# A change to a kernel

A Trainium2 kernel in raw Bass. Each change is traced through the code before it is run; then its result is given, and at the end why.

## The inputs

From the reference program:

~~~python
D_MODEL = 1024
BATCH = 1
SEQ = 2048
DEPTH = 1
CHUNK = 64
N_MIXERS = 3
PLE_DIM = 256
D_FF = 4 * D_MODEL
NORM_EPS = 1e-6
SSM_GROUP = 16
SSM_GROUPS = D_MODEL // SSM_GROUP
SSM_STATE = 64
DT_MIN = 1e-3
DT_MAX = 1e-1
CONV_WIDTH = 3
FOX_HEAD_DIM = 64
FOX_HEADS = D_MODEL // FOX_HEAD_DIM
Q_BLOCK = 128
N_SSM_LAYERS = len(range(0, DEPTH, N_MIXERS))
N_CONV_LAYERS = len(range(1, DEPTH, N_MIXERS))
N_FOX_LAYERS = len(range(2, DEPTH, N_MIXERS))
D_MIX = D_MODEL
EPS = 1e-6
NEG = -1e30
ATT_HEAD_DIM = 64
D_ATT = D_MIX // 4
ATT_HEADS = D_ATT // ATT_HEAD_DIM
ATT_LEFT_CHUNKS = 8
ATT_BAND = (ATT_LEFT_CHUNKS + 1) * CHUNK
MAX_REL = 128
N_REL = 2 * MAX_REL + 1
D_ML = D_MIX // 2
ML_HEADS = 4
ML_HEAD_DIM = D_ML // ML_HEADS
ML_CONV = 4
D_CONV = D_MIX - D_ATT - D_ML
CONV_WIDTH_2 = 31
IN_SIZES = (D_ATT, D_ATT, D_ATT, D_ATT,
            D_ML, D_ML, D_ML, D_ML, D_ML,
            ML_HEADS, ML_HEADS,
            D_CONV, D_CONV, D_CONV)
def setup_inputs(seed=0):
    out = dict(first_inputs(seed))
    for name, value in second_inputs(seed + 1).items():
        if name != "x":
            out[name + "_2"] = value
    return out
def setup_inputs(seed=0):
    import zlib
    import numpy as np
    out = dict(_drawn_inputs(seed))
    spreads = {}
    factors = {'norm_ple': 2.747, 'ssm_lam_re': 8.0, 'ml_b_i_2': 5.173}
    for name, (base, spread) in spreads.items():
        noise = np.random.default_rng([zlib.crc32(name.encode()), seed]).standard_normal(out[name].shape)
        drawn = base * np.exp(spread * noise) if base else spread * noise
        out[name] = __import__('jax').numpy.asarray(drawn.astype(out[name].dtype))
    for name, factor in factors.items():
        out[name] = (out[name] * factor).astype(out[name].dtype)
    return out
~~~

## The kernel

This version passes the check below. Parts that the changes do not touch are left out, as marked.

~~~python
from contextlib import ExitStack
import concourse.bass as bass
from concourse import mybir
ALU = mybir.AluOpType
ACT = mybir.ActivationFunctionType
AX = mybir.AxisListType
F32 = mybir.dt.float32
F32R = mybir.dt.float32r
P = 128
SEQ = 2048
D = 1024
EPS = 1e-6
# ... lines 13 to 17 left out
def tools(nc, ctx):
# ... lines 19 to 23 left out
    def sb(name, shape, dt=F32):
        return ctx.enter_context(nc.sbuf_tensor(name, shape, dt))
    def ps(name, shape):
        return ctx.enter_context(nc.psum_tensor(name, shape, F32))
    def sem(name):
        held.append(nc.alloc_semaphore(name))
        return held[-1]
# ... lines 31 to 33 left out
NP = 32
# ... lines 35 to 38 left out
QS = 2
NS = NP // QS
TB4 = 4
HALF = NP // 2
# ... lines 43 to 49 left out
    sb, ps, sem = tools(nc, ctx)
# ... lines 51 to 408 left out
def s5_states(nc, env, d, ctx):
    sb, ps, sem = tools(nc, ctx)
    U, Win, aT, xs = env["U"], env["Win"], env["aT"], env["xs"]
    SC, SU = 8, NCH // 8
    t1 = sb("s5_t1", [P, 2, NP, SU])
# ... lines 414 to 499 left out
    sb, ps, sem = tools(nc, ctx)
# ... lines 501 to 600 left out
    sb, ps, sem = tools(nc, ctx)
# ... lines 602 to 634 left out
NB = 2
TB = SEQ // NB
KD = D // P
F_GROUPS, F_TILES = 8, 4
N_GLU, N_MLP, N_PLE, N_FM, N_TM = 2 * KD, F_GROUPS * 2 * F_TILES, KD + 2, 20, 14
TILE_MLP = N_GLU
TILE_PLE = TILE_MLP + N_MLP
TILE_FM = TILE_PLE + N_PLE
TILE_TM = TILE_FM + N_FM
N_TILE = TILE_TM + N_TM
JOB_STAT1 = N_GLU
JOB_MLP = JOB_STAT1 + 1
JOB_STAT2 = JOB_MLP + F_GROUPS * (F_TILES + KD)
# ... lines 648 to 651 left out
JOB_TM = JOB_GI + 2
TM_COLS = [256, 512, 512, 512]
# ... lines 654 to 659 stand in the diff
KINDS += ["tm"] * (TM_JOBS[0] + TM_JOBS[1]) + ["tm_sigmoid"] * TM_JOBS[2] + ["tm_silu"] * TM_JOBS[3]
BY_ACT = [k in ("c_b", "silu", "tm_sigmoid", "tm_silu") for k in KINDS]
before = lambda j, by_act: sum(b == by_act for b in BY_ACT[:j])
# ... lines 663 to 680 left out
GAIN_OF = [0, 1, 3]
XADD_OF = [0, KD * F_GROUPS, KD + KD * F_GROUPS]
N_XADD = KD + KD * F_GROUPS + KD
assert N_TILE % 2 == 0 and N_JOB % 4 == 0
def dense(nc, env, d, ctx):
    ctx.callback(env["held"].close)
    sb, ps, sem = tools(nc, ctx)
    ident, eps = env["ident"], env["eps"]
    halves = lambda v: v.rearrange("p (a b) -> p a b", a=2)
    X = sb("X", [P, KD, TB])
    x_at = nc.sbuf_base - KD * TB * 4
    Tt = sb("Tt", [P, KD, TB])
# ... lines 693 to 716 stand in the diff
    c_w, c_b = sb("d_cw", [P, 2, C_TAPS]), sb("d_cb", [P, 2])
    gains = sb("gains", [P, 4, KD])
    gwr = sb("gwr", [P, KD, 8])
    gwh, gwl = sb("gwh", [P, KD, 8], F32R), sb("gwl", [P, KD, 8], F32R)
    GH = [FH[:].rearrange("p a b -> p (a b)").rearrange("p (k n) -> p k n", k=KD), None]
    GL = [FL[:].rearrange("p a b -> p (a b)").rearrange("p (k n) -> p k n", k=KD), None]
# ... lines 723 to 735 stand in the diff
    half = lambda n: slice(n * (TB // 2), (n + 1) * (TB // 2))
    ph_done, pl_done, gh_done, gl_done, ones_set = sem("ph_done"), sem("pl_done"), sem("gh_done"), sem("gl_done"), sem("ones_set")
# ... lines 738 to 741 left out
    with nc.Block() as block:
        @block.sync
        def _(sp):
# ... lines 745 to 748 left out
            def load(w, tile, s, n):
                free, at = (w + 1, tile) if n == 0 else (sp.snap(w + 1), sp.snap(tile, min_val=0, max_val=N_TILE - 1))
# ... lines 751 to 755 left out
            for tb in range(NB):
                tok = tb * TB
                for s in range(2):
                    load(tb * N_TILE + 2 + s, 2 + s, s, 0)
                sp.dma_start(X[:], d["x_feat"][:, :, tok:tok + TB].rearrange("k p n -> p k n")).then_inc(ld_x, 16)
# ... lines 761 to 767 stand in the diff
                        load(tb * N_TILE + 2 * i + s, 2 * i + s, s, 1)
                if tb + 1 < NB:
                    for s in range(2):
                        load(tb * N_TILE + N_TILE + s, s, s, 0)
                    sp.wait_ge(job_done, N_JOB * tb + (JOB_TM + sum(TM_JOBS[:3])))
                    sp.dma_start(YR[:], d["y_hi"][:, :, tok + TB:tok + 2 * TB].rearrange("k p n -> p k n")).then_inc(ld_y, 16)
# ... lines 774 to 777 left out
                sp.wait_ge(job_done, N_JOB * tb + N_JOB)
        @block.scalar
# ... lines 780 to 786 stand in the diff
                act.wait_ge(raw_loaded[s], 16 * w2 + 16)
                act.copy(dst, WR[s][:]).then_inc(hi_done, 1)
            def whi(w2, s):
                hi(w2, s, WH[s][:])
            act.wait_ge(ld_g, 32)
            act.copy(gwh[:], gwr[:]).then_inc(gh_done, 1)
            for s in range(2):
                whi(0, s)
            for tb in range(NB):
                job0, w0 = tb * N_JOB, tb * (N_TILE // 2)
# ... lines 797 to 846 left out
                act.preload_act_table_set("natural_log_exp_and_others")
# ... lines 848 to 867 stand in the diff
                for i in range(2):
                    hi(w0 + (TILE_PLE + 2) // 2, i, FH[:, 2 + i])
                act.wait_ge(ld_p, 16 * tb + 16)
                for k in range(2):
                    act.copy(FH[:, k], Tt[:, k]).then_inc(ph_done, 1)
# ... lines 873 to 888 left out
                def store_rows(i):
                    ks = X_PARTS[i]
# ... lines 891 to 901 left out
                def take(j):
                    src, fn = ps4[slot_of(j)][:], ACT.Sigmoid if KINDS[j] in ("c_b", "tm_sigmoid") else ACT.Silu
# ... lines 904 to 915 left out
                def store(j):
# ... lines 917 to 928 left out
                    elif KINDS[j] == "gi":
                        n = j - GI_AT
                        dst, src = d["gi"][:, tb * TB + n * (TB // 2):tb * TB + (n + 1) * (TB // 2)], v[0:8, 0]
                    else:
                        g, n = group_of(j)
                        per = TB // TM_JOBS[g]
                        dst = d["tm"][tb * TB + n * per:tb * TB + (n + 1) * per, sum(TM_COLS[:g]):sum(TM_COLS[:g + 1])]
                        dst = dst.rearrange("(t p) n -> p t n", p=P)
                        src = flat(v[:]).rearrange("p (t n) -> p t n", n=TM_COLS[g])
# ... lines 938 to 969 left out
        def _(pool):
# ... lines 971 to 976 stand in the diff
                pool.wait_ge(hi_done, w + 1)
                pool.tensor_tensor(dst, raw, src.bitcast(F32), ALU.subtract).then_inc(raw_free, 1)
            def wlo(w, s):
                lo(w, s, WL[s][:], WH[s][:], WR[s][:])
            for s in range(2):
# ... lines 982 to 1002 stand in the diff
                    pool.wait_ge(ph_done, 2 * tb + k + 1)
                    pool.tensor_tensor(FL[:, k], Tt[:, k], FH[:, k].bitcast(F32), ALU.subtract).then_inc(pl_done, 1)
# ... lines 1005 to 1010 stand in the diff
                for i in range(N_TM):
                    g = 0 if i < 2 else (i + 2) // 4
                    c = (i if i < 2 else (i - 2) % 4) * P
                    lo(w0 + (TILE_TM + i), i % 2, GL[g % 2][:, :, c:c + P], GH[g % 2][:, :, c:c + P],
                       WR[i % 2][:].rearrange("p (k n) -> p k n", k=KD))
                if tb + 1 < NB:
                    for s in range(2):
                        wlo(w0 + (N_TILE + s), s)
                    for n in range(2):
                        for k in range(KD):
                            pool.wait_ge(yh_done, 16 * tb + 8 * n + k + 1)
                            pool.tensor_tensor(AL[:, k, half(n)], YR[:, k, half(n)], AH[:, k, half(n)].bitcast(F32),
                                               ALU.subtract).then_inc(yl_done, 1)
        @block.vector
        def _(dve):
# ... lines 1026 to 1032 stand in the diff
            dve.memset(mx_tail[:], 0.0).then_inc(mc, 1)
            dve.sem_inc(conv_out, 1)
# ... lines 1035 to 1037 left out
            dve.tensor_tensor(gains[:, 3], gains[:, 2], gains[:, 3], ALU.mult).then_inc(tails_set, 1)
            dve.wait_ge(tails_set, 2)
            for tb in range(NB):
                job0 = tb * N_JOB
                def mix(job, base, m, s):
# ... lines 1043 to 1049 left out
                    xm = X[:, bass.ds(m, 1), :].rearrange("p o (a n) -> p (o a) n", a=2)
# ... lines 1051 to 1056 left out
                def add_up(n, acc):
                    dve.wait_ge(sq_done, 32 * tb + (n + 1))
                    first = n % 8 == 0 if n < 16 else n < 18
                    if first:
                        dve.tensor_copy(acc, square_at(n)).then_inc(acc_done, 1)
                    else:
                        dve.wait_ge(acc_done, 32 * tb + n)
                        dve.tensor_tensor(acc, acc, square_at(n), ALU.add).then_inc(acc_done, 1)
                def lo_part(i, k):
# ... lines 1066 to 1071 stand in the diff
                def last_norms():
                    dve.wait_ge(r_done, 4 * tb + 3)
                    dve.wait_ge(acc_done, 32 * tb + 32)
                    dve.tensor_tensor(V[0][:], R1, R1, ALU.mult).then_inc(rr_done, 1)
                    dve.wait_ge(rr_done, 2 * tb + 1)
                    dve.wait_ge(job_done, job0 + (JOB_STAT3 + 2))
# ... lines 1078 to 1094 left out
                for k in range(KD - 2):
                    lo_part(0, k)
                for k in range(KD - 2, KD):
                    add_up(k, halves(RB[:]))
# ... lines 1099 to 1137 stand in the diff
                def convolve(j, i):
                    x, out, m0 = MX[:, i % 2], V[j % 2], MC_INC * 8 * tb + MC_INC * i + 1
                    tail = slice(TB, TB + M_TAPS - 1)
                    dve.wait_ge(mc, m0)
                    dve.wait_ge(conv_out, 8 * tb + (i + 1))
                    dve.tensor_tensor(halves(x[:, M_TAPS - 1:]), ps4[slot_of(j)][:], halves(RB[:]), ALU.mult).then_inc(copied, 1)
# ... lines 1144 to 1146 left out
                    for k in range(M_TAPS):
                        xk = halves(x[:, k:k + TB])
                        dve.wait_ge(mc, m0 + (k + 1))
                        if k == 0:
                            step = dve.tensor_scalar(out[:], xk, m_w[:, i, 0:1], m_b[:, i:i + 1], ALU.mult, ALU.add)
                        else:
                            step = dve.scalar_tensor_tensor(out[:], xk, m_w[:, i, k:k + 1], out[:], ALU.mult, ALU.add)
                        step.then_inc(conv_out if k == M_TAPS - 1 else mc, 1)
                    dve.tensor_copy(mx_tail[:, i], x[:, tail]).then_inc(mc, 1)
                def add_tap(n):
                    k, t = n // 2, n % 2
                    xk = CU[:, t, k:k + TB]
                    if k == 0:
                        dve.wait_ge(cu_done, CU_INC * tb + 3 * t + 3)
                        step = dve.tensor_scalar(CV[:, t], xk, c_w[:, t, 0:1], c_b[:, t:t + 1], ALU.mult, ALU.add)
                    else:
                        dve.wait_ge(tap, N_TAP * tb + (n - 1))
                        step = dve.scalar_tensor_tensor(CV[:, t], xk, c_w[:, t, k:k + 1], CV[:, t], ALU.mult, ALU.add)
                    step.then_inc(tap, 1)
                taps = 0
                for j in range(N_COPY):
                    if not BY_ACT[j]:
                        dve.wait_ge(job_done, job0 + (JOB_FM + j + 1))
                    src = ps4[slot_of(j)]
# ... lines 1171 to 1217 left out
        def _(pe):
# ... lines 1219 to 1228 left out
            def two_by_parts(jobs, k_tiles, ah, al, wait, between=None):
                for ks in (range(k_tiles - 1), (k_tiles - 1,)):
                    for q, (slot, wh, wl) in enumerate(jobs):
                        for n, t in enumerate(halves_of):
                            for k in ks:
                                if n == 0 and q == 0:
                                    wait(k)
                                for i, (l, r) in enumerate(((wh(k), ah[:, k, t]), (wh(k), al[:, k, t]), (wl(k), ah[:, k, t]))):
                                    last = pe.matmul(ps4[slot][:, n], l, r, start=(k == 0 and i == 0),
                                                     stop=(k == k_tiles - 1 and i == 2))
                        if k_tiles - 1 in ks:
                            last.then_inc(job_done, 1)
                    if between and k_tiles - 1 not in ks:
                        between()
# ... lines 1243 to 1260 left out
            def job(slot, k_tiles, wh, wl, ah, al):
                for n in range(2):
                    last = product(ps4[slot][:, n], k_tiles, lambda k: three(wh, wl, ah, al, k, half(n)))
                last.then_inc(job_done, 1)
            def tile(s, at=0):
                return (lambda k: WH[s][:, (at + k) * P:(at + k + 1) * P]), (lambda k: WL[s][:, (at + k) * P:(at + k + 1) * P])
            def stat(slot, count, acc=RB[:]):
                pe.wait_ge(acc_done, count)
# ... lines 1269 to 1274 stand in the diff
                pe.wait_ge(copied, N_BY_DVE * tb + 4)
                pe.wait_ge(gated, N_BY_ACT * tb + 1)
                for n in range(2):
                    for j in range(2):
                        if n == 0:
                            pe.wait_ge(raw_free, w0 + (j + 3))
# ... lines 1281 to 1289 left out
                with pe.Fori(1, N_GLU // 4) as b:
                    for j in range(4):
                        pe.wait_ge(raw_free, w0 + 4 * b + (j + 3))
                        pe.wait_ge(mix_done if j % 2 else sg_done, 16 * tb + 2 * b + (j // 2 + 1))
                        job(j, KD, *tile(j % 2), AH, AL)
# ... lines 1295 to 1300 stand in the diff
                        two_by_passes([((JOB_MLP + f) % 4, *tile(f % 2), lambda f=f: pe.wait_ge(raw_free, w1 + (3 + f)))
                                       for f in range(2)], KD, AH, AL,
                                      lambda k: pe.wait_ge(ah_done, 24 * tb + (k + 1)),
                                      lambda k: pe.wait_ge(al_done, 24 * tb + (k + 1)),
# ... lines 1305 to 1326 stand in the diff
                gate01 = [((JOB_PLE + 2 * m) % 4, *tile(m)) for m in range(2)]
                def gate_part(m, ks):
                    slot, wh, wl = gate01[m]
                    for n, t in enumerate(halves_of):
# ... lines 1331 to 1406 left out
A_HEADS, A_DIM = 4, 64
A_TILES = A_HEADS * A_DIM // P
QB = 128
N_QB = SEQ // QB
WIN = 512 + QB
# ... lines 1412 to 1429 left out
    sb, ps, sem = tools(nc, ctx)
    ident, eps, rows = env["ident"], env["eps"], env["rows"]
    env["weights"] = ExitStack()
    env["wh"] = wh = nc.alloc_sbuf_tensor_at("o_wh", [P, KD, D], F32R, offset=nc.sbuf_top)
    env["wl"] = wl = env["weights"].enter_context(nc.sbuf_tensor("o_wl", [P, KD, D], F32R, side="right"))
# ... lines 1435 to 1458 left out
    sq_done, ms_done, ln_done, r_done, qk_done, spare_free = (
        sem(f"at_{n}") for n in ("sq_done", "ms_done", "ln_done", "r_done", "qk_done", "spare_free"))
    corner_done = sem("at_corner_done")
    s_done, b_done, n_done, e_done, t_done, p_done, pv_done, rc_done, zr_done, m_done, may_add = (
        sem(f"at_{n}") for n in ("s_done", "b_done", "n_done", "e_done", "t_done", "p_done", "pv_done", "rc_done", "zr_done",
                                 "m_done", "may_add"))
# ... lines 1465 to 1576 left out
            def copy(u, g):
                act.wait_ge(t_done, 2 * u + g + 1)
                if u >= 2:
                    act.wait_ge(pv_done, u - 1)
                nb = n_keys(u)
                act.copy(pT[:, u % 2, g, 0:nb], t_ps[:, 0:nb * QB].rearrange("p (t n) -> p t n", n=QB)).then_inc(p_done, 1)
# ... lines 1583 to 1751 left out
MC = 128
N_MC = SEQ // MC
M_SCALE = float(P) ** -0.5
M_W = M_HEADS * P
CW = P + 1
LG = 2
N_MIXED = KD
N_AM = KD - C_TILES
OT = P
# ... lines 1761 to 1763 left out
        sb, ps, sem = tools(nc, ctx)
# ... lines 1765 to 1770 left out
        self.ld, self.a_done, self.v_done, self.st, self.turned, self.tok_done = (
            sem(f"m_{n}") for n in ("ld_gates", "a_done", "v_done", "st_rows", "turned", "tok_done"))
# ... lines 1773 to 1788 left out
        a_done, v_done = self.a_done, self.v_done
# ... lines 1790 to 1799 left out
        n, v_done = [0], self.v_done
# ... lines 1801 to 1855 left out
def mlstm_chunks(nc, env, d, ctx):
# ... lines 1857 to 1861 left out
    sb, ps, sem = tools(nc, ctx)
    ident, eps, rows = env["ident"], env["eps"], env["rows"]
    H, R = M_HEADS, rows.n
# ... lines 1865 to 1868 left out
    ks = sb("m_ks", [P, 2, H, LG * MC])
# ... lines 1870 to 1896 left out
    cols = lambda c: slice(c % LG * MC, (c % LG + 1) * MC)
    landed = lambda c: 16 * (c // (2 * LG) + 1)
    names = ("e w wcp qp dm s kt sd kw num upd c neg den rec h hm sq rn r h2 h3 x om").split()
    S = {n: sem(f"m_{n}_done") for n in names}
    (e_done, w_done, wcp_done, qp_done, dm_done, s_done, kt_done, sd_done, kw_done, num_done, upd_done, c_done,
     neg_done, den_done, rec_done, h_done, hm_done, sq_done, rn_done, r_done, h2_done, h3_done, x_done, om_done) = S.values()
# ... lines 1903 to 2130 left out
    sb, ps, sem = tools(nc, ctx)
    ident, wh, wl = env["ident"], env["wh"], env["wl"]
# ... lines 2133 to 2228 left out
def tiles(w, cols, k_tiles=None):
# ... lines 2230 to 2243 left out
    glu, w1, w2 = a["ssm_w_glu"][0], a["mlp_w1"][0], a["mlp_w2"][0]
# ... lines 2245 to 2249 left out
    for fg in range(F_GROUPS):
# ... lines 2251 to 2318 left out
~~~

## The check

Each version is built for the chip and then run in the instruction-level simulator with its race detector on. The run must end, and the outputs must be finite and agree with the reference within bounds. A version can fail by a data race, a semaphore race, a deadlock, NaN or inf, wrong values, a read of memory that it has not written, or a refusal by the build. The simulator fills memory that was never written with NaN and refuses most reads of bytes that still belong to an earlier tile.

## Change 1, to the kernel above

~~~diff
--- before.py
+++ after.py
@@ -654,6 +654,12 @@
 TM_JOBS = [2, 4, 4, 4]
 N_JOB = JOB_TM + sum(TM_JOBS)
 N_COPY = N_JOB - JOB_FM
+N_OPS, WB = 14, 2 * P
+OP1 = {"T1": 0, "B11": 1}
+OP2 = {"T2": 0, "T4": 1, "T3": 2, "B21": 3, "B22": 4}
+F_OPS, F_SQ, F_T = 9, 5, 8
+RIGHT = {1: ("W11", "B11"), 2: ("W12", "B21"), 3: ("S4", "B22"), 4: ("W22", "T4"), 5: ("S1", "T1"), 6: ("S2", "T2"), 7: ("S3", "T3")}
+W_MAIN, W_SUM = {"W11": 0, "W12": 1, "S3": 2, "W22": 3}, {"S1": 0, "S2": 1, "S4": 2}
 C_B, C_A, C_Z, A_Z, M_QK, A_QK = (slice(*v) for v in ((0, 2), (2, 4), (4, 6), (6, 8), (8, 16), (16, 20)))
 GI_AT, TM_AT = N_FM, N_FM + 2
 KINDS = ["c_b"] * 2 + ["c_a"] * 2 + ["silu"] * 4 + ["conv"] * 8 + ["copy"] * 4 + ["gi"] * 2
@@ -693,24 +699,36 @@
     t_at = nc.sbuf_base - KD * TB * 4
     AH, AL = env["AHL"][:, 0], env["AHL"][:, 1]
     FH, FL = sb("FH", [P, F_TILES, TB], F32R), sb("FL", [P, F_TILES, TB], F32R)
+    f_end = nc.sbuf_base
     YR = nc.alloc_sbuf_tensor_at("YR", [P, KD, TB], F32, offset=nc.sbuf_base - 2 * F_TILES * TB * 4)
     SQ0 = nc.alloc_sbuf_tensor_at("SQ0", [P, 2, TB], F32, offset=nc.sbuf_base - 2 * F_TILES * TB * 4)
+    sb("w_pad", [P, WB])
+    OPS_H = nc.alloc_sbuf_tensor_at("OPS_H", [P, N_OPS, TB // 2], F32R, offset=t_at)
+    OPS_L = nc.alloc_sbuf_tensor_at("OPS_L", [P, N_OPS, TB // 2], F32R, offset=t_at + N_OPS * TB * 2)
+    we_at = t_at + 2 * N_OPS * TB * 2
+    WE = nc.alloc_sbuf_tensor_at("WE", [P, 3 * WB], F32, offset=we_at)
+    WEH = nc.alloc_sbuf_tensor_at("WEH", [P, 3 * WB], F32R, offset=we_at + 3 * WB * 4)
+    WEL = nc.alloc_sbuf_tensor_at("WEL", [P, 3 * WB], F32R, offset=we_at + 6 * WB * 4)
+    assert we_at + 9 * WB * 4 == f_end + WB * 4
     WR = [sb(f"WR{i}", [P, TB]) for i in range(2)]
     WH = [sb(f"WH{i}", [P, TB], F32R) for i in range(2)]
     WL = [sb(f"WL{i}", [P, TB], F32R) for i in range(2)]
-    SG = [sb(f"SG{i}", [P, 2, TB // 2]) for i in range(2)]
-    V = [sb(f"V{i}", [P, 2, TB // 2]) for i in range(2)]
+    VS = sb("VS", [P, 4 * TB])
+    TV = [VS[:, TB + i * (TB + TB // 2):TB + (i + 1) * (TB + TB // 2)] for i in range(2)]
+    V = [halves(TV[i][:, TB // 2:]) for i in range(2)]
+    SG = [halves(VS[:, 0:TB]), VS[:, TB:4 * TB].rearrange("p (a b) -> p a b", a=2)[:, :, 0:TB // 2]]
     RB = sb("RB", [P, TB])
     ones = sb("ones_d", [P, P])
     cv_n, cu_n = 2 * TB * 4, -(-2 * (C_TAPS - 1 + TB) * 4 // 32) * 32
     CU = nc.alloc_sbuf_tensor_at("CU", [P, 2, C_TAPS - 1 + TB], F32, offset=x_at)
     CV = nc.alloc_sbuf_tensor_at("CV", [P, 2, TB], F32, offset=x_at + cu_n)
     MX = nc.alloc_sbuf_tensor_at("MX", [P, 2, M_TAPS - 1 + TB], F32, offset=x_at + cv_n + cu_n)
+    gained_at = lambda k: Tt[:, 4 + k % 2]
     R1 = halves(Tt[:, 0])
     X_PARTS = (slice(0, 3), slice(3, KD))
     assert cu_n <= 3 * TB * 4
     RB1, RB2 = Tt[:, KD - 2], Tt[:, KD - 1]
-    square_at = lambda n: halves(SQ0[:, n % 2]) if n < 8 else V[n % 2][:] if n < 16 else halves(Tt[:, 2 + n % 2])
+    square_at = lambda n: halves(SQ0[:, n % 2]) if n < 8 else (SG[0], V[1])[n % 2] if n < 16 else halves(Tt[:, 2 + n % 2])
     ple = lambda F, m: (lambda k: F[:, 2 + m // 4, (2 * (m % 4) + k) * P:(2 * (m % 4) + k + 1) * P])
     cu_tail, mx_tail = sb("cu_tail", [P, 2, C_TAPS - 1]), sb("mx_tail", [P, 8, M_TAPS - 1])
     m_w, m_b = sb("d_mw", [P, 8, M_TAPS]), sb("d_mb", [P, 8])
@@ -723,13 +741,22 @@
     GH[1] = nc.alloc_sbuf_tensor_at("TH", [P, KD, 512], F32R, offset=t_at)[:]
     GL[1] = nc.alloc_sbuf_tensor_at("TL", [P, KD, 512], F32R, offset=t_at + KD * 512 * 4)[:]
     ps4 = [ps(f"ps_job{i}", [P, 2, TB // 2]) for i in range(4)]
-    print("DENSE", nc.sbuf_base, nc.sbuf_top)
     raw_loaded = [sem("raw_loaded0"), sem("raw_loaded1")]
     hi_done, raw_free = sem("w_hi_done"), sem("w_raw_free")
     job_done, sg_done, mix_done, xadd = sem("job_done"), sem("sg_done"), sem("mix_done"), sem("x_added")
     sq_done, acc_done, ln_done, r_done = sem("sq_done"), sem("acc_done"), sem("ln_done"), sem("r_done")
-    ah_done, al_done, xfin = sem("ah_done"), sem("al_done"), sem("x_final")
+    t_done, ah_done, al_done, xfin = sem("t_done"), sem("ah_done"), sem("al_done"), sem("x_final")
     relu_done, v_done, fh_done, fl_done = sem("relu_done"), sem("v_done"), sem("fh_done"), sem("fl_done")
+    tt_done, ws_done, weh_done, wel_done = sem("tt_done"), sem("ws_done"), sem("weh_done"), sem("wel_done")
+    p_done = {p: sem(f"p{p}_done") for p in (1, 2, 3, 5, 6, 7)}
+    p_read = {p: sem(f"p{p}_read") for p in (1, 2, 3, 5, 6, 7)}
+    x1_done, xu_done, u3_done, own_done = (sem(n) for n in ("x1_done", "xu_done", "u3_done", "own_done"))
+    C1, U2, U3 = (TV[0][:, i * (TB // 2):(i + 1) * (TB // 2)] for i in range(3))
+    def op_at(name, i):
+        return 2 * i + OP1[name] if name in OP1 else 4 + 5 * i + OP2[name]
+    def bank(p, q):
+        slot, n = {1: (1 + q % 2, 0), 5: (1, 1), 6: (3, 0), 3: (3, 1), 2: (2, 1), 7: (0, 0), 4: (0, 1)}[p]
+        return ps4[slot][:, n]
     ld_x, ld_y, ld_p, ld_g = sem("ld_x"), sem("ld_y"), sem("ld_p"), sem("ld_gains")
     yh_done, yl_done, scaled, rs_done = sem("yh_done"), sem("yl_done"), sem("scaled"), sem("rs_done")
     rsT = sb("rsT", [P, TB // P])
@@ -761,7 +788,7 @@
                 with sp.Fori(2, TILE_PLE // 2 + 1) as i:
                     for s in range(2):
                         load(tb * N_TILE + 2 * i + s, 2 * i + s, s, 1)
-                sp.wait_ge(al_done, 24 * tb + 10)
+                sp.wait_ge(job_done, N_JOB * tb + JOB_STAT2)
                 sp.dma_start(Tt[:, 0:2], d["p_feat"][:, :, tok:tok + TB].rearrange("k p n -> p k n")).then_inc(ld_p, 16)
                 with sp.Fori(TILE_PLE // 2 + 1, N_TILE // 2) as i:
                     for s in range(2):
@@ -780,7 +807,6 @@
         def _(act):
             act.sem_inc(sg_done, 2)
             act.sem_inc(gated, 1)
-            act.sem_inc(fh_done, 2)
             for s in range(2):
                 act.sem_inc(st_out[s], 16)
             def hi(w2, s, dst):
@@ -848,20 +874,76 @@
                 inverse_rms(JOB_STAT1, 1, halves(RB[:]))
                 def group(fg, last):
                     w1 = w0 + fg * F_TILES + TILE_MLP // 2
-                    for f in range(F_TILES):
-                        n = 32 * tb + 4 * fg + f
-                        act.wait_ge(job_done, job0 + fg * (F_TILES + KD) + (JOB_MLP + f + 1))
-                        whi(w1 + (f // 2 + 1), f % 2)
-                        act.wait_ge(relu_done, n + 1)
-                        act.activation(halves(FH[:, f]), SG[f % 2][:], ACT.Square).then_inc(fh_done, 1)
-                    if last:
-                        act.wait_ge(fl_done, 32 * tb + (4 * F_GROUPS + 2))
-                    for m2 in range(F_TILES):
-                        act.wait_ge(job_done, job0 + fg * (F_TILES + KD) + (JOB_MLP + F_TILES + 2 * m2 + 2))
-                        whi(w1 + (F_TILES + m2) // 2 + 1, m2 % 2)
-                        for k in (2 * m2, 2 * m2 + 1) if last else ():
+                    g = fg + F_GROUPS * tb
+                    jobs = job0 + fg * (F_TILES + KD)
+                    def hi_op(i, name, src):
+                        act.copy(OPS_H[:, op_at(name, i)], src).then_inc(fh_done, 1)
+                    def hi_main(q):
+                        act.wait_ge(ws_done, 16 * g + 4 * (q + 1))
+                        whi(w1 + (F_TILES + q) // 2, q % 2)
+                    def hi_sums(q):
+                        act.wait_ge(ws_done, 16 * g + 4 * (q + 1))
+                        act.wait_ge(p_done[3], 4 * g + q + 1)
+                        act.copy(WEH[:], WE[:]).then_inc(weh_done, 1)
+                    def first_product(q):
+                        act.wait_ge(p_done[1], 4 * g + q + 1)
+                        if q == 0:
+                            act.wait_ge(fl_done, F_OPS * g + (2 + 4))
+                        elif q == 1:
+                            act.wait_ge(own_done, g + 1)
+                        else:
+                            act.wait_ge(p_read[6], 4 * g + q)
+                            act.wait_ge(x1_done, 3 * g + q - 1)
+                        act.copy(C1, bank(1, q)).then_inc(p_read[1], 1)
+                    def squared(q):
+                        for k in (2 * q, 2 * q + 1) if last else ():
                             squares(8 + k, k, KD * F_GROUPS + k + 1)
                             hi_part(1, k)
+                    for f in range(2):
+                        act.wait_ge(job_done, jobs + (JOB_MLP + f + 1))
+                        whi(w1 + 1, f)
+                        act.wait_ge(tt_done, F_T * g + f + 1)
+                        act.copy(OPS_H[:, 2 * f:2 * f + 2].rearrange("p a b -> p (a b)"), TV[f][:, 0:TB]).then_inc(fh_done, 1)
+                    act.wait_ge(job_done, jobs + (JOB_MLP + 3))
+                    hi_main(0)
+                    hi_sums(0)
+                    act.wait_ge(v_done, F_SQ * g + 3)
+                    act.copy(OPS_H[:, 7:9], SG[0][:]).then_inc(fh_done, 1)
+                    act.wait_ge(tt_done, F_T * g + 5)
+                    act.copy(OPS_H[:, 4:7].rearrange("p a b -> p (a b)"), TV[0]).then_inc(fh_done, 1)
+                    act.wait_ge(job_done, jobs + (JOB_MLP + 4))
+                    hi_main(1)
+                    act.wait_ge(tt_done, F_T * g + 6)
+                    hi_op(1, "T2", TV[1][:, 0:TB // 2])
+                    act.wait_ge(v_done, F_SQ * g + 4)
+                    hi_op(1, "B22", SG[0][:, 1])
+                    first_product(0)
+                    act.wait_ge(tt_done, F_T * g + 7)
+                    hi_op(1, "T3", V[1][:, 1])
+                    act.wait_ge(v_done, F_SQ * g + 5)
+                    hi_op(1, "B21", SG[0][:, 0])
+                    act.wait_ge(tt_done, F_T * g + 8)
+                    hi_op(1, "T4", V[1][:, 0])
+                    first_product(1)
+                    hi_sums(1)
+                    act.wait_ge(job_done, jobs + (JOB_MLP + F_TILES + 2))
+                    hi_main(2)
+                    if last:
+                        act.wait_ge(fl_done, 2 + F_OPS * F_GROUPS * (tb + 1))
+                    squared(0)
+                    hi_sums(2)
+                    act.wait_ge(job_done, jobs + (JOB_MLP + F_TILES + 4))
+                    hi_main(3)
+                    first_product(2)
+                    squared(1)
+                    hi_sums(3)
+                    act.wait_ge(job_done, jobs + (JOB_MLP + F_TILES + 6))
+                    whi(w1 + F_TILES, 0)
+                    first_product(3)
+                    squared(2)
+                    act.wait_ge(job_done, jobs + (JOB_MLP + F_TILES + 8))
+                    whi(w1 + F_TILES, 1)
+                    squared(3)
                 with act.Fori(0, F_GROUPS - 1) as fg:
                     group(fg, False)
                 group(F_GROUPS - 1, True)
@@ -971,6 +1053,7 @@
             pool.memset(ones[:], 1.0 / D).then_inc(ones_set, 1)
             pool.sem_inc(raw_free, 2)
             pool.sem_inc(fl_done, 2)
+            pool.sem_inc(wel_done, 1)
             pool.wait_ge(gh_done, 1)
             pool.tensor_tensor(gwl[:], gwr[:], gwh[:].bitcast(F32), ALU.subtract).then_inc(gl_done, 1)
             def lo(w, s, dst, src, raw):
@@ -982,21 +1065,63 @@
                 wlo(s, s)
             for tb in range(NB):
                 w0 = tb * N_TILE
+                def lo_part(k):
+                    pool.wait_ge(ah_done, 24 * tb + (16 + k + 1))
+                    pool.wait_ge(t_done, 8 * tb + (k + 1))
+                    pool.tensor_tensor(AL[:, k], gained_at(k), AH[:, k].bitcast(F32), ALU.subtract).then_inc(al_done, 1)
                 with pool.Fori(0, N_GLU // 2) as b:
                     for s in range(2):
                         wlo(w0 + 2 * b + (s + 2), s)
-                def group(fg, last):
+                def group(fg):
                     w1 = w0 + fg * (2 * F_TILES) + TILE_MLP
-                    for f in range(F_TILES):
-                        wlo(w1 + (f + 2), f % 2)
-                        pool.wait_ge(fh_done, 32 * tb + 4 * fg + (f + 3))
-                        pool.wait_ge(v_done, 32 * tb + 4 * fg + (f + 3))
-                        pool.tensor_tensor(halves(FL[:, f]), V[f % 2][:], halves(FH[:, f]).bitcast(F32), ALU.subtract).then_inc(fl_done, 1)
-                    for m2 in range(F_TILES):
-                        wlo(w1 + (F_TILES + m2 + 2), m2 % 2)
-                with pool.Fori(0, F_GROUPS - 1) as fg:
-                    group(fg, False)
-                group(F_GROUPS - 1, True)
+                    g = fg + F_GROUPS * tb
+                    def lo_ops(n, at, src):
+                        pool.wait_ge(fh_done, F_OPS * g + n)
+                        pool.tensor_tensor(OPS_L[:, at], src, OPS_H[:, at].bitcast(F32), ALU.subtract).then_inc(fl_done, 1)
+                    def lo_op(n, name, src):
+                        lo_ops(n, op_at(name, 1), src)
+                    def lo_sums(q):
+                        pool.wait_ge(weh_done, 4 * g + q + 1)
+                        pool.tensor_tensor(WEL[:], WE[:], WEH[:].bitcast(F32), ALU.subtract).then_inc(wel_done, 1)
+                    rows = lambda v: v.rearrange("p (a b) -> p a b", b=TB // 2)
+                    for f in range(2):
+                        wlo(w1 + (f + 2), f)
+                        lo_ops(f + 1, slice(2 * f, 2 * f + 2), rows(TV[f][:, 0:TB]))
+                    wlo(w1 + F_TILES, 0)
+                    lo_sums(0)
+                    lo_ops(3, slice(7, 9), SG[0][:])
+                    lo_ops(4, slice(4, 7), rows(TV[0]))
+                    wlo(w1 + (F_TILES + 1), 1)
+                    lo_op(5, "T2", TV[1][:, 0:TB // 2])
+                    lo_op(6, "B22", SG[0][:, 1])
+                    lo_op(7, "T3", V[1][:, 1])
+                    lo_op(8, "B21", SG[0][:, 0])
+                    lo_op(9, "T4", V[1][:, 0])
+                    def add_c1(q):
+                        pool.wait_ge(p_read[1], 4 * g + q + 1)
+                        pool.wait_ge(xadd, N_XADD * tb + KD * fg + (KD + 2))
+                        xm = X[:, 2 * q, half(0)]
+                        pool.tensor_tensor(xm, xm, C1, ALU.add).then_inc(x1_done, 1)
+                    def add_u2(q):
+                        pool.wait_ge(p_read[6], 4 * g + q + 1)
+                        pool.wait_ge(p_read[5], 4 * g + q + 1)
+                        xm = X[:, 2 * q, half(1)]
+                        pool.tensor_tensor(xm, xm, U2, ALU.add).then_inc(xu_done, 1)
+                    lo_sums(1)
+                    add_c1(1)
+                    wlo(w1 + (F_TILES + 2), 0)
+                    add_u2(1)
+                    lo_sums(2)
+                    add_c1(2)
+                    wlo(w1 + (F_TILES + 3), 1)
+                    add_u2(2)
+                    lo_sums(3)
+                    wlo(w1 + 2 * F_TILES, 0)
+                    add_c1(3)
+                    add_u2(3)
+                    wlo(w1 + (2 * F_TILES + 1), 1)
+                with pool.Fori(0, F_GROUPS) as fg:
+                    group(fg)
                 for i in range(2):
                     lo(w0 + (TILE_PLE + 2 + i), i, FL[:, 2 + i], FH[:, 2 + i], WR[i][:])
                 for k in range(2):
@@ -1005,6 +1130,8 @@
                 with pool.Fori(0, KD // 2) as b:
                     for s in range(2):
                         wlo(w0 + 2 * b + (TILE_PLE + 4 + s), s)
+                for k in range(KD):
+                    lo_part(k)
                 with pool.Fori(0, N_FM // 2 - 1) as b:
                     for s in range(2):
                         wlo(w0 + 2 * b + (TILE_FM + s + 2), s)
@@ -1026,7 +1153,6 @@
             dve.memset(V[0][:, 0, 0:1], 0.0).then_inc(mix_done, 2)
             dve.memset(V[0][:, 0, 1:2], 0.0).then_inc(xadd, 2)
             dve.sem_inc(gsc_done, 2)
-            dve.sem_inc(v_done, 2)
             dve.memset(V[0][:, 0, 3:4], 0.0).then_inc(copied, 4)
             dve.wait_ge(copied, 4)
             dve.memset(cu_tail[:], 0.0).then_inc(tails_set, 1)
@@ -1066,6 +1192,11 @@
                     dve.wait_ge(ah_done, 24 * tb + (8 * i + k + 1))
                     dve.scalar_tensor_tensor(AL[:, k], X[:, k], gains[:, GAIN_OF[i], k:k + 1], AH[:, k].bitcast(F32),
                                              ALU.mult, ALU.subtract).then_inc(al_done, 1)
+                def gained(k):
+                    dve.wait_ge(xadd, N_XADD * tb + (2 + XADD_OF[2] + k + 1))
+                    if k >= 2:
+                        dve.wait_ge(al_done, 24 * tb + (16 + k - 1))
+                    dve.tensor_scalar(gained_at(k), X[:, k], gains[:, GAIN_OF[2], k:k + 1], None, ALU.mult).then_inc(t_done, 1)
                 def last_sums(k):
                     for n, acc in ((16 + 2 * k, RB1), (17 + 2 * k, RB2)):
                         add_up(n, halves(acc))
@@ -1099,39 +1230,168 @@
                 for k in range(KD - 2, KD):
                     lo_part(0, k)
                 def group(fg, last):
-                    for f in range(F_TILES):
-                        n = 32 * tb + 4 * fg + f
-                        dve.wait_ge(r_done, 4 * tb + 1)
-                        dve.wait_ge(job_done, job0 + fg * (F_TILES + KD) + (JOB_MLP + f + 1))
-                        dve.wait_ge(fh_done, n + 1)
-                        dve.wait_ge(v_done, n + 1)
-                        dve.scalar_tensor_tensor(SG[f % 2][:], ps4[(JOB_MLP + f) % 4][:], 0.0, halves(RB[:]),
+                    g = fg + F_GROUPS * tb
+                    jobs = job0 + fg * (F_TILES + KD)
+                    w1 = tb * (N_TILE // 2) + fg * F_TILES + TILE_MLP // 2
+                    n1, n2 = (slice(i, i + 1) for i in range(2))
+                    def relu_square(f, dst, ns, n):
+                        dve.wait_ge(job_done, jobs + (JOB_MLP + f + 1))
+                        dve.scalar_tensor_tensor(dst[:, ns], ps4[(JOB_MLP + f) % 4][:, ns], 0.0, halves(RB[:])[:, ns],
                                                  ALU.max, ALU.mult).then_inc(relu_done, 1)
-                        dve.wait_ge(relu_done, n + 1)
-                        dve.wait_ge(fl_done, n + 1)
-                        dve.tensor_tensor(V[f % 2][:], SG[f % 2][:], SG[f % 2][:], ALU.mult).then_inc(v_done, 1)
+                        dve.wait_ge(relu_done, F_SQ * g + n)
+                        dve.tensor_tensor(dst[:, ns], dst[:, ns], dst[:, ns], ALU.mult).then_inc(v_done, 1)
+                        dve.wait_ge(v_done, F_SQ * g + n)
+                    def second_t2(i):
+                        dve.wait_ge(fl_done, F_OPS * g + (2 + i + 1))
+                        t1 = TV[i][:, 0:TB // 2]
+                        dve.tensor_tensor(t1, SG[0][:, 1], t1, ALU.subtract).then_inc(tt_done, 1)
+                    def second_t3(i):
+                        dve.tensor_tensor(V[i][:, 1], SG[0][:, 1], V[i][:, 1], ALU.subtract).then_inc(tt_done, 1)
+                    def second_t4(i):
+                        dve.wait_ge(tt_done, F_T * g + 3 + 3 * i)
+                        dve.tensor_tensor(V[i][:, 0], SG[0][:, 0], TV[i][:, 0:TB // 2], ALU.subtract).then_inc(tt_done, 1)
+                    def weight_sums(q):
+                        w, n = WR[q % 2], 16 * g + 4 * q
+                        part = lambda i: slice(i * WB, (i + 1) * WB)
+                        dve.wait_ge(raw_loaded[q % 2], 16 * (w1 + (F_TILES + q) // 2) + 16)
+                        dve.wait_ge(wel_done, 4 * g + q + 1)
+                        dve.tensor_tensor(WE[:, part(0)], w[:, part(2)], w[:, part(3)], ALU.add).then_inc(ws_done, 1)
+                        dve.wait_ge(ws_done, n + 1)
+                        dve.tensor_tensor(WE[:, part(1)], WE[:, part(0)], w[:, part(0)], ALU.subtract).then_inc(ws_done, 1)
+                        dve.tensor_tensor(w[:, part(2)], w[:, part(0)], w[:, part(2)], ALU.subtract).then_inc(ws_done, 1)
+                        dve.wait_ge(ws_done, n + 2)
+                        dve.tensor_tensor(WE[:, part(2)], w[:, part(1)], WE[:, part(1)], ALU.subtract).then_inc(ws_done, 1)
+                    def x_half(q, m, n):
+                        return X[:, 2 * q + m, half(n)]
+                    def done(p, q):
+                        dve.wait_ge(p_done[p], 4 * g + q + (2 if p == 3 else 1))
+                    def fifth(q):
+                        done(5, q)
+                        for m in range(2):
+                            xm = x_half(q, m, 1)
+                            step = dve.tensor_tensor(xm, xm, bank(5, q), ALU.add)
+                        step.then_inc(p_read[5], 1)
+                    def sixth(q):
+                        done(6, q)
+                        dve.wait_ge(p_read[1], 4 * g + q + 1)
+                        if q > 1:
+                            dve.wait_ge(xu_done, 3 * g + q - 1)
+                        dve.tensor_tensor(U2, C1, bank(6, q), ALU.add).then_inc(p_read[6], 1)
+                    def seventh(q):
+                        done(7, q)
+                        dve.wait_ge(p_read[6], 4 * g + q + 1)
+                        dve.tensor_tensor(U3, U2, bank(7, q), ALU.add).then_inc(p_read[7], 1)
+                        dve.wait_ge(p_read[7], 4 * g + q + 1)
+                        dve.wait_ge(p_read[5], 4 * g + q + 1)
+                        xm = x_half(q, 1, 1)
+                        dve.tensor_tensor(xm, xm, U3, ALU.add)
+                        xm = x_half(q, 1, 0)
+                        dve.tensor_tensor(xm, xm, U3, ALU.add).then_inc(u3_done, 1)
+                    def own_adds():
+                        dve.wait_ge(p_read[5], 4 * g + 1)
+                        dve.wait_ge(p_read[6], 4 * g + 1)
+                        for v, n in ((C1, 0), (U2, 1)):
+                            xm = x_half(0, 0, n)
+                            step = dve.tensor_tensor(xm, xm, v, ALU.add)
+                        step.then_inc(own_done, 1)
+                    def third(q):
+                        done(3, q)
+                        if q:
+                            dve.wait_ge(xu_done, 3 * g + q)
+                        else:
+                            dve.wait_ge(own_done, g + 1)
+                        xm = x_half(q, 0, 1)
+                        dve.tensor_tensor(xm, xm, bank(3, q), ALU.add).then_inc(p_read[3], 1)
+                    def second(q):
+                        done(2, q)
+                        if q:
+                            dve.wait_ge(x1_done, 3 * g + q)
+                        xm = x_half(q, 0, 0)
+                        dve.tensor_tensor(xm, xm, bank(2, q), ALU.add).then_inc(p_read[2], 1)
+                    def fourth(q):
+                        dve.wait_ge(job_done, jobs + (JOB_MLP + F_TILES + 2 * q + 2))
+                        dve.wait_ge(u3_done, 4 * g + q + 1)
+                        xm = x_half(q, 1, 0)
+                        dve.tensor_tensor(xm, xm, bank(4, q), ALU.add).then_inc(xadd, 2)
+                    def sums(q, i):
+                        if last:
+                            add_up(8 + 2 * q + i, halves(RB[:]))
+                    def lows(k):
+                        if last:
+                            lo_part(1, k)
+                    dve.wait_ge(r_done, 4 * tb + 1)
+                    dve.wait_ge(fl_done, F_OPS * g + 2)
+                    for f in range(2):
+                        relu_square(f, V[f], slice(0, 2), f + 1)
+                        dve.tensor_tensor(TV[f][:, 0:TB // 2], V[f][:, 1], V[f][:, 0], ALU.subtract).then_inc(tt_done, 1)
+                    weight_sums(0)
+                    relu_square(2, SG[0], slice(0, 2), 3)
+                    second_t2(0)
+                    second_t3(0)
+                    second_t4(0)
+                    weight_sums(1)
+                    dve.wait_ge(fl_done, F_OPS * g + (2 + 3))
+                    relu_square(3, SG[0], n2, 4)
+                    second_t2(1)
+                    second_t3(1)
+                    relu_square(3, SG[0], n1, 5)
+                    fifth(0)
+                    second_t4(1)
                     if last:
                         dve.wait_ge(al_done, 24 * tb + 8)
-                    for m in range(KD):
-                        dve.wait_ge(job_done, job0 + fg * (F_TILES + KD) + (JOB_MLP + F_TILES + m + 1))
-                        xm = halves(X[:, m])
-                        dve.tensor_tensor(xm, xm, ps4[(JOB_MLP + F_TILES + m) % 4][:], ALU.add).then_inc(xadd, 1)
-                        if last:
-                            add_up(8 + m, halves(RB[:]))
-                            lo_part(1, m)
+                    sixth(0)
+                    own_adds()
+                    seventh(0)
+                    third(0)
+                    second(0)
+                    fourth(0)
+                    fifth(1)
+                    weight_sums(2)
+                    sixth(1)
+                    sums(0, 0)
+                    seventh(1)
+                    third(1)
+                    second(1)
+                    sums(0, 1)
+                    fourth(1)
+                    fifth(2)
+                    weight_sums(3)
+                    sixth(2)
+                    sums(1, 0)
+                    seventh(2)
+                    third(2)
+                    second(2)
+                    sums(1, 1)
+                    fourth(2)
+                    fifth(3)
+                    sixth(3)
+                    sums(2, 0)
+                    seventh(3)
+                    third(3)
+                    second(3)
+                    sums(2, 1)
+                    fourth(3)
+                    for k in range(KD - 2):
+                        lows(k)
+                    sums(3, 0)
+                    sums(3, 1)
+                    lows(KD - 2)
+                    lows(KD - 1)
                 with dve.Fori(0, F_GROUPS - 1) as fg:
                     group(fg, False)
                 group(F_GROUPS - 1, True)
                 for m in range(KD):
+                    if m == KD - 1:
+                        for k in range(2):
+                            gained(k)
                     scale_gate(m)
                     if m and m < KD - 1:
                         last_sums(m - 1)
                     mix(JOB_PLE, KD, m, m % 2)
-                for k in range(KD - 1):
-                    lo_part(2, k)
                 for k in (KD - 2, KD - 1):
                     last_sums(k)
-                lo_part(2, KD - 1)
+                for k in range(2, KD):
+                    gained(k)
                 last_norms()
                 def slot_free(j):
                     dve.wait_ge(st_out[j % 2], 16 * N_STORE * tb + 16 * ((j - FIRST_V) // 2 + 1))
@@ -1269,6 +1529,7 @@
                 for n in range(2):
                     last = pe.matmul(ps4[slot][:, n], ones[:], acc[:, n * (TB // 2):(n + 1) * (TB // 2)], start=True, stop=True)
                 last.then_inc(job_done, 1)
+            pe.sem_inc(p_done[3], 1)
             pe.wait_ge(ones_set, 1)
             for tb in range(NB):
                 w0 = tb * N_TILE
@@ -1295,6 +1556,60 @@
                 def group(fg, first):
                     w1 = w0 + fg * (2 * F_TILES) + TILE_MLP
                     x1 = N_XADD * tb + KD * fg
+                    g = fg + F_GROUPS * tb
+                    def product_of(p, q, ks=(0, 1)):
+                        w, b = RIGHT[p]
+                        s, at = (q % 2, W_MAIN[w]) if w in W_MAIN else (None, W_SUM[w])
+                        wh, wl = (WEH, WEL) if s is None else (WH[s], WL[s])
+                        for i in ks:
+                            cols, op = slice((2 * at + i) * P, (2 * at + i + 1) * P), op_at(b, i)
+                            for n, (l, r) in enumerate(((wh, OPS_H), (wh, OPS_L), (wl, OPS_H))):
+                                last = pe.matmul(bank(p, q), l[:, cols], r[:, op], start=(i == 0 and n == 0), stop=(i == 1 and n == 2))
+                        if 1 in ks:
+                            last.then_inc(job_done, 2) if p == 4 else last.then_inc(p_done[p], 1)
+                    def operands(n):
+                        if n:
+                            pe.wait_ge(fl_done, F_OPS * g + (2 + n))
+                    def product1(q):
+                        pe.wait_ge(raw_free, w1 + (F_TILES + q + 3))
+                        if q == 0:
+                            pe.wait_ge(relu_done, F_SQ * g + 3)
+                            operands(2)
+                        elif q > 1:
+                            pe.wait_ge(p_read[1], 4 * g + q - 1)
+                        product_of(1, q)
+                    def product5(q):
+                        pe.wait_ge(wel_done, 4 * g + q + 2)
+                        if q:
+                            pe.wait_ge(p_read[5], 4 * g + q)
+                        product_of(5, q)
+                    def product2(q, ks=(0, 1), n=0):
+                        operands(n)
+                        if q:
+                            pe.wait_ge(p_read[2], 4 * g + q)
+                        product_of(2, q, ks)
+                    def product6(q, ks=(0, 1), n=0):
+                        operands(n)
+                        if q:
+                            pe.wait_ge(p_read[6], 4 * g + q)
+                        product_of(6, q, ks)
+                    def product3(q, n=0):
+                        operands(n)
+                        if q:
+                            pe.wait_ge(p_read[3], 4 * g + q)
+                        product_of(3, q)
+                    def product7(q, n=0):
+                        operands(n)
+                        if q:
+                            pe.wait_ge(p_read[7], 4 * g + q)
+                        else:
+                            pe.wait_ge(relu_done, F_SQ * g + 5)
+                        product_of(7, q)
+                    def product4(q, n=0):
+                        operands(n)
+                        if q:
+                            pe.wait_ge(xadd, x1 + (KD + 2 + 2 * q))
+                        product_of(4, q)
                     if first:
                         pe.wait_ge(mix_done, 16 * tb + (KD - 1 + 2))
                         pe.wait_ge(sg_done, 16 * tb + (KD + 2))
@@ -1305,22 +1620,36 @@
                                       lambda: stat(JOB_STAT1 % 4, 32 * tb + 8))
                     for f in range(2 if first else 0, F_TILES):
                         pe.wait_ge(raw_free, w1 + (f + 3))
-                        pe.wait_ge(xadd, x1 + (f + 5 + 2))
+                        pe.wait_ge(xadd, x1 + ((6 if f == 0 else KD) + 2))
+                        if f == 0:
+                            pe.wait_ge(p_read[5], 4 * g)
                         if (JOB_MLP + f) % 4 == JOB_STAT1 % 4:
                             pe.wait_ge(r_done, 4 * tb + 1)
                         job((JOB_MLP + f) % 4, KD, *tile(f % 2), AH, AL)
-                    pe.wait_ge(raw_free, w1 + (F_TILES + 3))
-                    pe.wait_ge(relu_done, 32 * tb + 4 * fg + 2)
-                    two_by_parts([((JOB_MLP + F_TILES + m) % 4, *tile(0, m * F_TILES)) for m in range(2)], F_TILES, FH, FL,
-                                 lambda k: pe.wait_ge(fl_done, 32 * tb + 4 * fg + (k + 1 + 2)))
-                    for m in range(2, KD):
-                        if m % 2 == 0:
-                            pe.wait_ge(raw_free, w1 + (F_TILES + m // 2 + 3))
-                        if m < 4:
-                            pe.wait_ge(relu_done, 32 * tb + 4 * fg + (m + 1))
-                        else:
-                            pe.wait_ge(xadd, x1 + (KD + m - 3 + 2))
-                        job((JOB_MLP + F_TILES + m) % 4, F_TILES, *tile(m // 2 % 2, m % 2 * F_TILES), FH, FL)
+                    product1(0)
+                    product5(0)
+                    product2(0, (0,), 3)
+                    product6(0, (0,), 4)
+                    product1(1)
+                    product6(0, (1,), 5)
+                    product3(0, 6)
+                    product7(0, 7)
+                    product2(0, (1,), 8)
+                    product4(0, 9)
+                    product2(1)
+                    product5(1)
+                    product6(1)
+                    product3(1)
+                    product7(1)
+                    product4(1)
+                    for q in (2, 3):
+                        product1(q)
+                        product5(q)
+                        product6(q)
+                        product3(q)
+                        product7(q)
+                        product2(q)
+                        product4(q)
                 group(0, True)
                 with pe.Fori(1, F_GROUPS) as fg:
                     group(fg, False)
~~~

### Trace

1. Hunks in order.
- Constants: `N_OPS`, `WB`, and the tables `OP1`, `OP2`, `RIGHT`, `W_MAIN`, `W_SUM`.
- Buffers: `OPS_H/L` and `WE/WEH/WEL` laid over `Tt`, `FH`, `FL` and a new `w_pad`. `VS` replaces `SG` and `V`. `gained_at` is Tt 4/5, and `square_at` uses SG[0]/V[1] for n 8..15.
- Semaphores: `t_done`, `tt_done`, `ws_done`, `weh_done`, `wel_done`, `p_done`, `p_read`, x/u/own. `bank()` maps the products to PSUM.
- SP: the p_feat load waits on `job_done`.
- ACT: the seed of `fh_done` goes and the group is new.
- Pool: `wel_done` is seeded, the group is new, `lo_part` moves here.
- DVE: the seed of `v_done` goes, the group is new, `gained` replaces `lo_part(2, ..)`.
- PE: `p_done[3]` is seeded and there are seven products per pair of output tiles.

2. Bytes. Tt is 32768, FH 16384, FL 16384: 65536 from `t_at`. OPS_H and OPS_L take 14*512*4 = 28672 each, ending at 57344. The three WE tensors take 3072 each, ending at 66560 = 65536 + 1024, which `w_pad` supplies; the assert holds. VS is 16 KiB, equal to the old SG plus V. Growth is 1 KiB.

3. Is VS cut without overlap? SG[0] is floats 0:1024, TV[0] 1024:2560, TV[1] 2560:4096. V[0] is 1536:2560 and V[1] 3072:4096. SG[1] takes 1024:1536 and 2560:3072, outside both V. In the group, C1 is 1024:1536, U2 is V[0][:,0], U3 is V[0][:,1].

4. Algebra. A weight tile holds m0 k0..3, then m1 k0..3, so parts 0..3 are W11, W12, W21, W22. `weight_sums` yields S1=W21+W22, S2=S1-W11, S3=W11-W21 (in place), S4=W12-S2. Operands: T1=B12-B11, T2=B22-T1, T3=B22-B12, T4=B21-T2. Outputs are P1+P2; P1+P6+P5+P3; P1+P6+P7+P4; P1+P6+P7+P5. This is the Winograd form, and the reversed sign of T4 suits the addition of P4. The indices agree: TV[0] is T2,T4,T3 into 4:7; SG[0] is B21,B22 into 7:9; i=1 uses 9..13.

5. Banks. JOB_MLP = 17, so f=0..3 use slots 1,2,3,0. product1(0) waits `F_SQ * g + 3`, so slots 1, 2, 3 are read. product7 waits count 5, covering both halves of slot 0, before product4. The start of product2(0,(0,)) clears bank (2,1), while product1(1) uses (2,0). The Trainium skill's page on PSUM makes the cleared region one 2 KiB bank, so the split accumulation survives. ACT reading (1,0) beside DVE reading (1,1) is likewise two banks.

6. Reuse of banks. product1(2) waits `p_read[1]` 4g+1 and product1(3) waits 4g+2. Products 5, 6, 3, 7, 2 wait their own reads; product4(q) waits xadd 8fg+10+2q. xadd after the GLU stage is 10, so this is the current group's fourth(q-1). The next group's f=0 writes slot 1: xadd 8fg+8 means six adds of the previous group, hence P1(2) is read, and `p_read[5]` 4g covers P5(3). f=1..3 wait all eight adds.

7. Operand counts. Per group fh_done and fl_done gain 9, v_done and relu_done 5, tt_done 8. Old seeds survive only in fl_done (2), matched by `2 + n`. product2 first part waits 3 (B21 of i=0), product6 waits 4 then 5, product3 waits 6, product7 7, product2 8, product4 9. Each names the right copy in ACT's order. Can DVE overwrite an operand before Pool reads it? `second_t2(i)` waits fl 2+i+1, after T1/B11 of i; f=3 waits fl 5 before SG[0] is replaced. Both close.

8. Weights. hi_main(0) follows job f=2, the last reader of WH[0]; hi_main(1) follows job f=3. hi_main(2) waits jobs+4+2, product4(0) complete. The TensorE page says matmuls complete in program order, so all q=0 main products are over. WEH rewriting waits p_done[3] 4g+q+1, seeded with 1, thus product3(q-1); products 5 and 6 precede it. WE rewriting waits wel 4g+q+1, which is lo_sums(q-1). WR is changed in place only after raw_loaded; ACT and Pool read it after ws_done, and raw_free then permits a reload.

9. X, C1 and U2. For q=0, `own_adds` adds both after p_read[5] and p_read[6]; third(0) waits own_done, and second(0) follows that wait. For q=1..3 Pool adds C1 to half 0 and U2 to half 1: x1_done and xu_done reach 3g+q, the values second and third await. ACT rewrites C1 for q=2 after p_read[6] 4g+2 and x1_done 3g+1. sixth(2) waits xu_done 3g+1. The next group's V[0] write follows third(3) and second(3), so Pool has left it. At q=0, C1 replaces T2 after fl 6, and sixth(0) follows that copy, which also frees U2 and U3. Two adds under one increment are safe for the semaphore on the later one, DVE being strict FIFO as the skill states.

10. Is there a cycle of waits, in the last group especially? DVE weight_sums(2) needs lo_sums(1), which needs hi_sums(1) after product3(0) and first_product(1); own_done for the latter comes after sixth(0), whose products need only tile q=1 and fl 7. ACT hi_main(2) then passes, and squared(0) needs fourth(0), already behind. sums(0,0) on DVE follows weight_sums(2), so ACT can reach sq_done. weight_sums(3) follows fifth(2), whose product needs lo_sums(2), i.e. hi_sums(2) after squared(0) and product3(1). At q=3, whi(w1+4) needs product4(2), whose xadd comes from fourth(1). Nothing turns back. lows(0..5) before sums(3,0) need only squared(0..2).

11. Group edges and totals. job_done gains 4 + 4*2 = 12, giving 17 + 96 = 113 = JOB_STAT2, so the p_feat load starts when no product reads OPS. FH and FL parts 2:4 for PLE are written after ACT's wait on +8. Squares in SG[0] and V[1] start after fl 2+72(tb+1). Could a PLE gate overwrite square 14 in SG[0]? STAT2 itself waits on the accumulation of 16 and its result precedes scaling; the exact sigmoid waits are left out.

12. Third norm. gained(k) waits xadd 2+72+k+1, PLE mix k. Tt 4/5 are clear of RB1/RB2 at 6/7 and squares at 2/3. gained(k>=2) waits al 16+k-1, lo_part(k-2). Pool also waits ah_done 16+k+1. Is AL still read by the last gate when gained(0) comes early? hi_part(2, 0) overwrites AH, read by the same jobs, so ah_done should carry that order; its body is left out. Pool's first FM tiles lie in the earlier loop, so its lo_part wait blocks nothing needed.

13. Legality. Pool touches only SBUF; PSUM reads are on ACT and DVE, one PSUM tensor each. F32R operands are written through F32R tensors.

14. Weighing: no fault emerged. The riskiest access is ACT's rewrite of C1 while Pool and DVE consume it, closed by `act.wait_ge(x1_done, 3 * g + q - 1)` with the p_read[6] wait. Residual doubt lies in hidden uses of SG, V, AL and the semaphore total. A pass is the forecast.

Verdict before the run: it passes the check (chance of passing: 80 in 100).

### Result

The version passed the check.

## Why change 1 passed

A near version failed with a data race:

~~~text
RaceCondition: Single-core race (core 0)
WRITE(VS) without proper synchronization with prior op READ(VS) which is DVE instruction #434, but this WRITE is only synchronized with DVE instructions through #433.
Prior Instruction I-5270 : DVE TensorTensor wait:S[p6_read]>=R[DVE_tmp_5185] out=[dt.float32@X_set:[[8192, 128], [1, 512]]] in=[dt.float32@X_set:[[8192, 128], [1, 512]], dt.float32@VS_set+1024:[[4096, 128], [1, 512]]] op=AluOpType.add 
Current Instruction I-3211 : ACT TensorCopy wait:S[p6_read]>=R[Activation_tmp_3158] out=[dt.float32@VS_set+1024:[[4096, 128], [1, 512]]] in=[dt.float32@ps_job2_set:[[1024, 128], [1, 512]]]  update:S[p1_read]++1
~~~

From that version to this one:

~~~diff
--- before.py
+++ after.py
@@ -890,8 +890,9 @@
                         if q == 0:
                             act.wait_ge(fl_done, F_OPS * g + (2 + 4))
+                        elif q == 1:
+                            act.wait_ge(own_done, g + 1)
                         else:
                             act.wait_ge(p_read[6], 4 * g + q)
-                            if q > 1:
-                                act.wait_ge(x1_done, 3 * g + q - 1)
+                            act.wait_ge(x1_done, 3 * g + q - 1)
                         act.copy(C1, bank(1, q)).then_inc(p_read[1], 1)
                     def squared(q):
~~~

The place most easily broken is the second rewrite of `C1` in a group. In `first_product(1)`, ACT copies `bank(1, 1)`, which is in `ps4[2]`, over `VS` floats 1024 to 1535. The q=0 value there has two readers on DVE: `sixth(0)`, then the first add of `own_adds`.

Besides `p_done[1]`, the near version waited in `first_product(1)` only for `p_read[6]` at 4g+1. `sixth(0)` raises that count itself, before `own_adds` has read `C1`.

The message shows this pair. I-5270 is a DVE add into `X` that reads `VS_set+1024` and waits on `p6_read`. I-3211 is the ACT copy from `ps_job2` into the same floats, synchronized only through DVE #433 while the read is #434. That #433 is `sixth(0)` is likely.

This version waits `act.wait_ge(own_done, g + 1)`. The increment sits on the second add of `own_adds`, behind the `C1` read on DVE, whose queue is strict FIFO by the Trainium skill's page on PSUM. For q=2 and 3 the readers are `sixth(q-1)` on DVE and `add_c1(q-1)` on Pool, covered by `p_read[6]` at 4g+q and `x1_done` at 3g+q-1.

The rule comes from code and message: an overwrite must be ordered behind the last reader on each engine that reads, here by a wait for an increment at or behind it.

On a chip. No chip run of this version is shown, and a pass in the simulator leaves that open.

The trace in hindsight. The forecast was right, but the trace gave the deciding line only in passing. Step 10 says `first_product(1)` waits on own_done, as a question of deadlock. Step 9 ties own_done to `third(0)` and treats ACT's writes of `C1` at q=0 and q=2, not the one at q=1.

Step 14 is false at q=1: it says the rewrite is "closed by `act.wait_ge(x1_done, 3 * g + q - 1)` with the p_read[6] wait". That branch serves q=2 and 3; at q=1 the wait is `own_done` at g+1.

The byte sums, the 9/5/8 increments, the 113 jobs and the xadd counts recount correctly. Step 12's order on `AH`/`AL` and step 11's PLE gate rested on left-out lines; the pass settles both doubts for the checker only.

To carry over. When a scratch buffer's reader differs by trip (DVE's `own_adds` at q=0, Pool's `add_c1` later), list every reader of each trip and check that the next overwrite is ordered behind the last of them on each engine, as here by waiting for an increment at or behind it, not only for one raised by an earlier reader.
